# A change to a kernel

A Trainium2 kernel in raw Bass. Each change is traced through the code before it is run; then its result is given, and at the end why.

## The inputs

From the reference program:

~~~python
D_MODEL = 1024
BATCH = 1
SEQ = 512
DEPTH = 2
DEC_BATCH = 8
DEC_SEQ = 1
PAST_LEN = 1024
PAGE_SIZE = 128
N_HEADS = 16
QK_NOPE = 64
QK_ROPE = 32
V_HEAD = 64
Q_LORA = 384
KV_LORA = 256
ROPE_THETA = 10000.0
ATTN_SCALE = (QK_NOPE + QK_ROPE) ** -0.5
Q_BLOCK = 128
POOL_WINDOWS = (2, 4, 8, 16)
N_POOL_GROUPS = len(POOL_WINDOWS)
POOL_GROUP_WIDTH = D_MODEL // N_POOL_GROUPS
POOL_CTX = max(POOL_WINDOWS) - 1
N_EXPERTS = 16
N_EXPERT_GROUPS = 4
EXPERTS_PER_GROUP = N_EXPERTS // N_EXPERT_GROUPS
TOP_K = 2
D_EXPERT = 512
N_MIXERS = 2
N_MLA_LAYERS = (DEPTH + 1) // 2
N_POOL_LAYERS = DEPTH // 2
ALPHA = (2 * DEPTH) ** 0.25
BETA = (8 * DEPTH) ** -0.25
LN_EPS = 1e-5
RMS_EPS = 1e-6
kernel_name = 'mla_pool_hybrid_shared_router_moe_deepnorm_step'
~~~

The reference program's inputs, by name, type and shape:

~~~text
x_prompt: float32 [1, 512, 1024]
x_sample: float32 [8, 1, 1024]
cache_ckv: float32 [1, 80, 128, 256]
cache_krope: float32 [1, 80, 128, 32]
state_pool: float32 [1, 8, 15, 1024]
page_table: int32 [8, 8]
w_dq: float32 [1, 1024, 384]
g_q: float32 [1, 384]
w_uq: float32 [1, 384, 1536]
w_dkv: float32 [1, 1024, 288]
g_kv: float32 [1, 256]
w_uk: float32 [1, 256, 16, 64]
w_uv: float32 [1, 256, 16, 64]
w_o: float32 [1, 1024, 1024]
w_pool: float32 [1, 4, 256, 256]
pool_scale: float32 [1, 1024]
w_router: float32 [1024, 16]
router_bias: float32 [16]
w_gate: float32 [2, 16, 1024, 512]
w_up: float32 [2, 16, 1024, 512]
w_down: float32 [2, 16, 512, 1024]
ln1_g: float32 [2, 1024]
ln1_b: float32 [2, 1024]
ln2_g: float32 [2, 1024]
ln2_b: float32 [2, 1024]
~~~

## The kernel

This version passes the check below. Parts that the changes do not touch are left out, as marked.

~~~python
from contextlib import ExitStack
import numpy as np
import concourse.bass as bass
from concourse import mybir
D = 1024
SEQ = 512
DB = 8
TOK = SEQ + DB
P = 128
NT = SEQ // P + 1
KD = D // P
H, NOPE, ROPE, VH = 16, 64, 32, 64
PAIRS = H // 2
QL, KVL = 384, 256
MQ, MKV = QL // P, KVL // P
HQ = NOPE + ROPE
PAGE, NPAGES, NPHYS = 128, 8, 80
PAST = PAGE * NPAGES
BATCHES = DB // 2
# ... lines 20 to 22 left out
CTX = 15
# ... lines 24 to 28 left out
HALF = TOK // 2
# ... lines 30 to 41 left out
def constants():
    parts, place, at = [], {}, 0
# ... lines 44 to 48 left out
        place[name] = (at, dims or a.shape[1:])
# ... lines 50 to 74 left out
        for ab in range(2):
# ... lines 76 to 78 left out
    band_s = np.zeros((DB * CTX, 4, DB), np.float32)
    own_s = np.zeros((DB, 4, DB), np.float32)
# ... lines 81 to 111 left out
def build(nc, t, consts_shape, place):
    ctx = ExitStack()
    with ctx:
# ... lines 115 to 119 left out
        X = sb("X", [P, NT, D])
        gb = sb("gb", [P, 4, D])
        held = consts_shape[1] - LATE
        C = sb("C", [P, held])
# ... lines 124 to 126 left out
        arena = sb("arena", [P, 15152])
        PS = ctx.enter_context(nc.psum_tensor("PS", [P, 4096], F32))
        def view(buf, off, *dims):
            n = int(np.prod(dims))
            ap = buf[:, off:off + n]
            if len(dims) == 2:
                return ap.rearrange("p (a b) -> p a b", a=dims[0])
            if len(dims) == 3:
                return ap.rearrange("p (a b c) -> p a b c", a=dims[0], b=dims[1])
            return ap
        def const(name):
            off, dims = place[name]
# ... lines 139 to 142 left out
        def bank(b, *dims, off=0):
            return view(PS, 512 * b + off, *(dims or (512,)))
        ident, ones, before = const("ident"), const("ones"), const("before")
        rope_q, cos_k, sin_k = const("rope_q"), const("cos_k"), const("sin_k")
        causal, own_sample = const("causal"), const("own_sample")
        band, band_s, own_s = const("band"), const("band_s"), const("own_s")
        slot0, slot_over, steps = const("slot0"), const("slot_over"), const("steps")
        before_e, earlier, prefer = const("before_e"), const("earlier"), const("prefer")
# ... lines 151 to 156 left out
        R0, R1 = ring
        wo = view(R0, 0, KD, D)
        V = [view(R0, 8192, 4, P), view(R0, 8192 + 512, 4, P)]
        kraw = view(R0, 8192, NT, ROPE)
        krot = view(R0, 8192 + 160, NT, ROPE)
        gkv = view(R0, 8192 + 320, KVL)
        rtmp = view(R0, 8192 + 576, 4, 80)
        rq = view(R0, 8192 + 900, TOK)
        sqj = view(R0, 8192 + 1420, KVL)
        kdup = view(R0, 8192 + 1680, NT, 4, ROPE)
        wdq = view(R1, 0, KD, QL)
        wdkv = view(R1, 3072, KD, KVL + ROPE)
# ... lines 169 to 173 left out
        wuk = view(R1, 8280, MKV, P)
        qT = [view(R1, 8536, TOK), view(R1, 9056, TOK)]
        kT = [view(R1, 9576, SEQ), view(R1, 10088, SEQ)]
        osb = view(R1, 10600, 4, P)
        ckp = [[view(R1, 4096 * slot + 2048 * ab, NPAGES, KVL) for ab in range(2)] for slot in range(3)]
        krp = view(R0, 10240, 2 * DB, P)
        zero_src = view(R1, 11264, D)
        oT = view(arena, 0, PAIRS, TOK)
# ... lines 182 to 188 stand in the diff
        olat = view(arena, 9472, MKV, DB, H)
        kpT = [[view(arena, 7168 + 1024 * c, PAST) for c in range(MKV)], [view(R0, 8192 + 1024 * c, PAST) for c in range(MKV)]]
        krT = [view(C, place["rope_q"][0] + 256 * ab, 2, P) for ab in range(2)]
        ps_s = view(arena, 9728, 512 + DB)
        psT_s = view(arena, 10248, 4, P)
        psT_new = view(arena, 10760, P)
        qb = [view(arena, 10888 + 192 * a, 3, 2, 32) for a in range(2)]
        wuv = view(arena, 11328, MKV, D)
        cq = view(arena, 13376, MQ, TOK)
        qs = view(arena, 7000, PAIRS, 16)
        qr = view(arena, 14936, DB, H)
        xe = [view(arena, 768 * s, CAP // 32, D // 4) for s in range(2)]
        xeT = [view(arena, 2048 + 768 * s, KD, CAP) for s in range(2)]
        sg = [view(arena, 3584 + 384 * s, KF, CAP) for s in range(2)]
        h = [view(arena, 4352 + 384 * s, KF, CAP) for s in range(2)]
        ys = [view(arena, 5120 + 1024 * s, D) for s in range(2)]
        yT = view(arena, 7168, KD, CAP)
        ya = [view(arena, at, D) for at in (7168, 8192, 5120)]
        yb = [view(arena, at, D) for at in (9216, 10240, 6144)]
        yl = [(ya[i], yb[i]) for i in range(3)] + [(view(arena, at, D), view(arena, at + D, D)) for at in (2048, 0)]
        diag = view(arena, 13104, NT - 1, 2, P)
        sum_at = (0, 2, 6, 4)
        state = view(arena, 0, D)
# ... lines 212 to 239 left out
        s_mneg, s_sum, s_inv = view(small, 60, 1), view(small, 61, 1), view(small, 62, 1)
# ... lines 241 to 244 left out
        onat = view(arena, 13376, KVL)
        qz = view(arena, 13632, DB, 4, 32)
        fold4, fold2 = view(arena, 14656, P), view(arena, 14656 + P, 64)
        s_min, s_other, s_total = view(small, 63, 1), view(small, 64, 1), view(small, 65, 1)
        page_ids = ids[:, 0:64]
# ... lines 250 to 259 left out
        page_ld = [sem(f"page_ld{s}") for s in range(3)]
        kr_ld, fold_ld = sem("kr_ld"), sem("fold_ld")
# ... lines 262 to 280 left out
        ql_ps, qb_set, tp_ps, sc_ps, new_masked, smin_set, sexp_set, sinv_set = (
            sem(n) for n in ("ql_ps", "qb_set", "tp_ps", "sc_ps", "new_masked", "smin_set",
                             "sexp_set", "sinv_set"))
        tp_ev = [sem("tp_ev_dve"), sem("tp_ev_act")]
        spT_ps, spT_ev, pv_ps, onat_set, ol_ps, ol_ev, uv_ps, uv_ev = (
            sem(n) for n in ("spT_ps", "spT_ev", "pv_ps", "onat_set", "ol_ps", "ol_ev", "uv_ps", "uv_ev"))
        mix_ps = sem("mix_ps")
        ln_z, ln_out = ([sem(f"{n}_{L}") for L in range(2)] for n in ("ln_z", "ln_out"))
# ... lines 289 to 297 left out
            two = ("wg_ld", "wu_ld", "wd_ld", "xe_ld", "y_st", "gate_ps", "up_ps", "down_ps")
            one = ("xeT_set", "sg_set", "h_set", "yT_set", "back_ps", "y_set")
            return {n: [sem(f"{n}{s}_{L}") for s in range(2)] for n in two} | {n: sem(f"{n}_{L}") for n in one}
        S = [expert_sems(0), expert_sems(1)]
        block = ctx.enter_context(nc.Block())
# ... lines 303 to 319 stand in the diff
                eng.sem_inc(passed, 1)
        @block.sync
        def _(sp):
            sp.dma_start(C[:, 0:P], t["consts"][:, 0:P]).then_inc(x_ld[0], 16)
            for i in range(4):
                sp.dma_start(X[:, i, :], t["x_prompt"][0, P * i:P * (i + 1), :]).then_inc(x_ld[i], 16)
            sp.dma_start(X[0:DB, 4, :], t["x_sample"][:, 0, :]).then_inc(x_ld[4], 16)
            sp.dma_start(wdq, t["w_dq"][0].rearrange("(k p) n -> p k n", p=P)).then_inc(wdq_ld, 16)
            sp.dma_start(C[:, P:], t["consts"][:, P:held]).then_inc(c_ld, 16)
# ... lines 329 to 332 left out
            sp.dma_start(page_ids[0:1, :], t["page_table"].rearrange("b n -> (b n)").unsqueeze(0)).then_inc(pt_ld, 16)
            def load_pair(j):
                sp.dma_start(wqn, t["w_uq"][0].rearrange("(m p) n -> p m n", p=P)[:, :, bass.ds(2 * HQ * j, 2 * HQ)]
                             ).then_inc(wqn_ld, 16)
                sp.dma_start(wuk, t["w_uk"][0].rearrange("(m p) h d -> p m (h d)", p=P)[:, :, bass.ds(P * j, P)]
# ... lines 338 to 349 left out
            for i in range(4):
                sp.dma_start(t["o_ckv_p"][0, 0, P * i:P * (i + 1), :], ckv[:, i, :]).then_inc(latent_st, 16)
                sp.dma_start(t["o_kr_p"][0, 0, P * i:P * (i + 1), :], krot[:, i, :]).then_inc(latent_st, 16)
            sp.dma_start(t["o_ckv_s"][0, :, 0, :], ckv[0:DB, 4, :]).then_inc(latent_st, 16)
            sp.dma_start(t["o_kr_s"][0, :, 0, :], krot[0:DB, 4, :]).then_inc(latent_st, 16)
            sp.dma_start(t["o_pool_s"][0, :, 0:CTX - 1, :], t["state_pool"][0, :, 1:CTX, :]).then_inc(out_st, 16)
# ... lines 356 to 361 left out
            with sp.Fori(2, PAIRS) as j:
# ... lines 363 to 365 left out
                sp.dma_start(xs[bass.ds(ZSTEP * CAP * (j - 2), ZSTEP * CAP), :].rearrange("(a p) d -> p a d", p=CAP),
# ... lines 367 to 369 left out
            sp.wait_ge(pv_ps, 1)
            load_pages(sp, 0, 0, page_ld[0])
            load_pages(sp, 0, 1, page_ld[0])
            sp.dma_start(view(arena, 14656, LATE), t["consts"][:, held:]).then_inc(fold_ld, 16)
            load_pages(sp, 1, 0, page_ld[1])
            load_pages(sp, 1, 1, page_ld[1])
# ... lines 376 to 383 stand in the diff
                    sp.wait_ge(*gate_free)
                sp.dma_start(wg[s], t["w_gate"][L, bass.ds(e, 1), :, :].rearrange("a (p k) f -> p (a k) f", p=P)
                             ).then_inc(q["wg_ld"][s], 16)
                if up_free:
                    sp.wait_ge(*up_free)
                sp.dma_start(wu[s], t["w_up"][L, bass.ds(e, 1), :, :].rearrange("a (p k) f -> p (a k) f", p=P)
# ... lines 390 to 392 left out
                sp.dma_start(wd[s], t["w_down"][L, bass.ds(e, 1), :, :].rearrange("a (k p) d -> p (a k) d", p=P)
                             ).then_inc(q["wd_ld"][s], 16)
            for L in range(2):
                q = S[L]
                if L == 0:
                    load_expert(0, 0, 1, gate_free=(pv_ps, BATCHES + 1))
                    load_expert(0, 1, 0, gate_free=(mix_ps, NT), down_free=(lg_ps, 1))
                else:
# ... lines 401 to 403 left out
                    sp.dma_start(state[0:DB * CTX, :], t["state_pool"][0].rearrange("b c d -> (b c) d")).then_inc(st_ld, 16)
# ... lines 405 to 408 left out
                    sp.dma_start(t["o_pool_p"][0, 0, :, :], X[P - CTX:P, 3, :]).then_inc(pool_out, 16)
                    sp.dma_start(t["o_pool_s"][0, :, CTX - 1, :], X[0:DB, 4, :]).then_inc(pool_out, 16)
# ... lines 411 to 418 left out
            sp.dma_start(t["o_y_s"][:, 0, :], X[0:DB, 4, :]).then_inc(out_st, 16)
            for i in range(4):
                sp.wait_ge(ln_out[1], NT + i + 2)
                sp.dma_start(t["o_y_p"][0, P * i:P * (i + 1), :], X[:, i, :]).then_inc(out_st, 16)
# ... lines 423 to 425 left out
        def _(pe):
# ... lines 427 to 582 left out
            pe.wait_ge(kr_ready, 3)
            pair(0, 0, False, True)
            with pe.Fori(0, PAIRS // 2 - 1) as u:
                pair(2 * u + 1, 1, True, True)
                pair(2 * u + 2, 0, True, True)
# ... lines 588 to 603 stand in the diff
                if u == 3:
                    pe.wait_ge(kr_ld, 16 * NPAGES * (DB + 1))
                for n in range(10):
                    N = 10 * u + n
                    if n == 8:
# ... lines 609 to 616 stand in the diff
                            src = ckp[u % 3][ab][:, 4 * hf + a, P * c:P * (c + 1)]
                        else:
                            src = krp[:, 2 * (2 * u + n - 8) + a, :]
                        last = nc.tensor.transpose(bank(page_bank[N % 3], 4, P)[:, a, :], src, ident)
                    last.then_inc(tp_ps, 1)
            def score_pages(u):
                pe.wait_ge(tp_ev[0], 5 * u + 5)
                pe.wait_ge(tp_ev[1], 5 * u + 5)
                pe.wait_ge(qb_set, u + 1)
                for c in range(MKV):
# ... lines 627 to 629 left out
                for a in range(4):
                    for g in range(4):
                        nc.tensor.matmul(bank(0, 4, P)[32 * g:32 * g + 32, a, :], qz[:, 2 * u + g % 2, a, :],
                                         krT[g % 2][:, g // 2, :], start=False, stop=(a == 3))
                for c in range(3):
                    for g in range(4):
                        last = nc.tensor.matmul(bank(1, DB)[32 * g:32 * g + 32, :], qb[u % 2][:, c, g % 2, :], ckT[:, c, SEQ:TOK],
                                                start=(c == 0), stop=(c == 2))
                last.then_inc(sc_ps, 1)
            def weigh_pages(u):
# ... lines 640 to 657 stand in the diff
                    score_pages(u)
                    if u:
                        weigh_pages(u - 1)
                    if u < BATCHES - 1:
# ... lines 662 to 667 stand in the diff
                    nc.tensor.transpose(bank(6, P, off=256)[0:DB, :], ps_s[:, 512:512 + DB], ident).then_inc(spT_ps, 1)
                weigh_pages(BATCHES - 1)
                turn_latent_out(BATCHES - 1)
                pe.wait_ge(ol_ev, BATCHES)
                for j in range(PAIRS):
                    for c in range(MKV):
                        for at in (0, 64):
                            last = nc.tensor.matmul(bank(3, PAIRS, DB, 2, off=256)[at:at + 64, j, :, :],
                                                    wuv[:, c, P * j + at:P * j + at + 64], olat[:, c, :, 2 * j:2 * j + 2],
                                                    start=(c == 0), stop=(c == MKV - 1))
                last.then_inc(uv_ps, 1)
            def mix(L, i):
                n, b0 = rows_of(i), 2 * (i % 2)
                if i >= 2:
                    pe.wait_ge(ln_z[L], i - 1)
                if i == NT - 1:
                    for k in range(KD):
                        for g in range(4):
                            out = bank(0, 256)[32 * g:32 * g + n, :]
                            if L == 0:
                                last = nc.tensor.matmul(out, oT[:, k, SEQ:TOK], wo[:, k, 256 * g:256 * (g + 1)],
                                                        start=(k == 0), stop=(k == KD - 1))
                            elif k < 2:
                                last = nc.tensor.matmul(out, poolT[:, 2 * g + k, SEQ:TOK], wpool[:, 2 * g + k, :],
                                                        start=(k == 0), stop=(k == 1))
                elif L == 0:
                    for hf in range(2):
                        for k in range(KD):
                            last = nc.tensor.matmul(bank(b0 + hf)[0:n, :], oT[:, k, P * i:P * i + n],
                                                    wo[:, k, 512 * hf:512 * (hf + 1)], start=(k == 0), stop=(k == KD - 1))
                else:
                    for g in range(4):
                        for kk in range(2):
                            last = nc.tensor.matmul(view(PS, 512 * b0 + 256 * g, 256)[0:n, :],
                                                    poolT[:, 2 * g + kk, P * i:P * i + n], wpool[:, 2 * g + kk, :],
                                                    start=(kk == 0), stop=(kk == 1))
                last.then_inc(mix_ps, 1)
            def pool(i):
                pe.wait_ge(ln_out[0], NT + i + 1)
                if i < 4:
                    for g in range(2):
                        b = turn()
                        for c in range(4):
                            k = 4 * g + c
                            out = bank(b, 4, P)[:, c, :]
                            for at in (0, 64):
                                last = nc.tensor.matmul(out[at:at + 64, :], X[:, i, P * k + at:P * k + at + 64],
                                                        band[:, min(i, 1), k // 2, 0:P], start=True, stop=(i == 0))
                            for at in (0, 64) if i else ():
                                last = nc.tensor.matmul(out[at:at + 64, 0:CTX], X[:, i - 1, P * k + at:P * k + at + 64],
                                                        band[:, 1, k // 2, P:BAND], start=False, stop=True)
                        last.then_inc(turn_ps, 1)
                else:
                    b = turn()
                    pe.wait_ge(st_ld, 32)
                    for k in range(KD):
                        out = bank(b, KD, DB)[:, k, :]
                        nc.tensor.matmul(out, state[0:DB * CTX, P * k:P * (k + 1)], band_s[0:DB * CTX, k // 2, :],
                                         start=True, stop=False)
                        last = nc.tensor.matmul(out, X[0:DB, 4, P * k:P * (k + 1)], own_s[0:DB, k // 2, :],
                                                start=False, stop=True)
                    last.then_inc(turn_ps, 1)
            def router(L, i):
                n = rows_of(i)
                pe.wait_ge(ln_out[L], i + 1)
                for g in range(2):
                    transpose_x(i, g, turn()).then_inc(turn_ps, 1)
                pe.wait_ge(turn_ev, turns[0])
                if i == 0:
                    pe.wait_ge(lg_zero, L + 1)
                for k in range(KD):
                    for at in range(0, n, 64):
                        m = min(64, n - at)
                        last = nc.tensor.matmul(bank(6, NT, E)[at:at + m, i, :], xr[L][i][:, k, at:at + m], wr[:, k, :],
                                                start=(k == 0), stop=(k == KD - 1))
                if i == NT - 1:
                    last.then_inc(lg_ps, 1)
            def counts(L):
                pe.wait_ge(sel_set, L + 1)
                nc.tensor.matmul(bank(6, NT * E, off=128), before, r_sel, start=True, stop=True)
                last = nc.tensor.matmul(bank(6, NT * E, off=208), ones, r_sel, start=True, stop=True)
                last.then_inc(cnt_ps, 1)
            def experts(L):
                q = S[L]
                def turn_back(tl):
                    pe.wait_ge(q["yT_set"], 2 * tl + 2)
                    for m in range(KD):
                        last = nc.tensor.transpose(bank(4 + m // 4, 4, P)[0:CAP, m % 4, :], yT[:, m, :], ident)
                    last.then_inc(q["back_ps"], 1)
                def tile(u, s):
# ... lines 758 to 781 left out
                    def down(m, blocks):
                        for f in blocks:
                            for at in (0, 64):
                                last = nc.tensor.matmul(bank(4 + m // 4, 4, CAP)[at:at + 64, m % 4, :],
                                                        wd[w][:, f, P * m + at:P * m + at + 64], h[s][:, f, :],
# ... lines 787 to 798 left out
                nh = pe.value_load(n_half[0:1, 0:1], min_val=E // 2, max_val=TILES // 2)
                with pe.Fori(0, nh) as u:
                    for s in range(2):
                        tile(u, s)
                turn_back(2 * nh)
            pe.wait_ge(wo_ld, 16)
            pe.wait_ge(act_ev, 4 * PAIRS)
# ... lines 806 to 820 stand in the diff
            router(0, 4)
            counts(0)
            experts(0)
            pool_turns = []
            def residual(i):
                for hf in range(2):
                    nc.tensor.matmul(bank(sum_at[i] + hf), ident, X[:, i, 512 * hf:512 * (hf + 1)], start=True, stop=False)
            def weighed_rows(i):
                pe.wait_ge(last_gath[i], last_rows[i])
                for which in range(2):
                    for hf in range(2):
                        last = nc.tensor.matmul(bank(sum_at[i] + hf), diag[:, i, which, :], yl[i][which][:, 512 * hf:512 * (hf + 1)],
                                                start=False, stop=(which == 1))
# ... lines 834 to 837 left out
            def mix_pooled(i):
# ... lines 839 to 841 left out
                mix(1, i)
# ... lines 843 to 862 left out
        def _(pool_e):
# ... lines 864 to 873 left out
            def load_keys(half):
                for n in range(4):
                    page = pool_e.value_load(page_ids[0:1, bass.ds(4 * half + n, 1)], min_val=0, max_val=NPHYS - 1)
                    pool_e.dma_start(krp[:, bass.ds(half, 1), ROPE * n:ROPE * (n + 1)],
                                     t["cache_krope"][0, bass.ds(page, 1), :, :].rearrange("a p d -> p a d")).then_inc(kr_ld, 16)
            hold(pool_e, wqn_ld, 16)
            hold(pool_e, pt_ld, 16)
            copy_even()
            copy_odd()
            with pool_e.Fori(1, PAIRS) as j:
                hold(pool_e, wqn_ld, 16 * (j + 1))
                hold(pool_e, q_ps, 4 * j - 2)
                copy_even()
                hold(pool_e, q_ps, 4 * j)
                copy_odd()
                load_keys(j - 1)
            def shift(L, i):
                n = rows_of(i)
                if i == 0:
                    hold(pool_e, gb_ld[L][1], 32)
                hold(pool_e, ln_gam, i + 1)
# ... lines 895 to 902 stand in the diff
                q = S[L]
                hold(pool_e, idx_set, 2 * (L + 1))
                hold(pool_e, zero_st, 16 * (PAIRS - 1))
                hold(pool_e, ln_out[L], NT)
                for i in range(NT):
                    for idx in (idx_a, idx_b):
                        pool_e.indirect_dma_start(
                            xs[:, :], bass.IndirectOffsetOnAxis(ap=idx[0:rows_of(i), i:i + 1], axis=0),
                            X[0:rows_of(i), i, :], None).then_inc(scat, 16)
                hold(pool_e, scat, 160 * (L + 1))
                if L == 0:
                    hold(pool_e, q["xeT_set"], 1)
                    pool_e.dma_start(gb[:, 0, :], bcast(t["ln1_g"][1])).then_inc(gb_ld[1][0], 16)
                    pool_e.dma_start(gb[:, 1, :], bcast(t["ln1_b"][1])).then_inc(gb_ld[1][0], 16)
                hold(pool_e, tab_set, 2 * L + 2)
                nh = pool_e.value_load(n_half[0:1, 0:1], min_val=E // 2, max_val=TILES // 2)
                for s in range(2):
                    hold(pool_e, q["y_st"][s], 16 * nh + 16)
                def gather(i):
                    n, s = rows_of(i), i % 3
                    if i >= 3:
                        hold(pool_e, ln_z[L], NT + i - 2)
                    for idx, y in ((idx_a, ya), (idx_b, yb)):
                        pool_e.indirect_dma_start(y[s][0:n, :], None, yd[:, :],
                                                  bass.IndirectOffsetOnAxis(ap=idx[0:n, i:i + 1], axis=0)).then_inc(gath[s], 16)
# ... lines 928 to 947 left out
                if L == 0:
                    hold(pool_e, ln_out[0], 2 * NT)
                    pool_e.dma_start(gb[:, 2, :], bcast(t["ln2_g"][1])).then_inc(gb_ld[1][1], 16)
                    pool_e.dma_start(gb[:, 3, :], bcast(t["ln2_b"][1])).then_inc(gb_ld[1][1], 16)
        @block.scalar
        def _(act):
            act.wait_ge(kraw_zero, 1)
            for i in range(NT):
                act.wait_ge(xt_ps, 2 * i + 2)
                nc.scalar.activation(XT[:, 4:8, P * i:P * i + rows_of(i)], bank((2 * i + 1) % 4, 4, P)[:, :, 0:rows_of(i)],
                                     ACT.Copy).then_inc(xt_ev[1], 1)
            for n in range(2 * MQ):
                act.wait_ge(cq_copied, n + 1)
                part = (slice(None), n // 2, slice(HALF * (n % 2), HALF * (n % 2 + 1)))
                nc.scalar.activation(sq[part], cq[part], ACT.Square).then_inc(cq_squared, 1)
            act.wait_ge(c_ld, 16)
            for i in range(NT):
# ... lines 965 to 968 left out
                nc.scalar.activation(sqj[0:n, :], raw[:, 0:KVL], ACT.Square, accum_out=ss[0:n, i:i + 1]).then_inc(kv_ss, 1)
# ... lines 970 to 977 left out
            for i in range(NT):
                n = rows_of(i)
                act.wait_ge(ck_ps, i + 1)
                nc.scalar.activation(ckT[:, :, P * i:P * i + n], bank(6 + i % 2, 3, P)[:, :, 0:n], ACT.Copy).then_inc(ck_ev, 1)
            def take_v(odd, n):
                act.wait_ge(for_act, n)
                nc.scalar.activation(V[odd], bank(4, 4, P), ACT.Copy).then_inc(act_ev, 1)
            def take_k(j, n):
                act.wait_ge(for_act, n)
                nc.scalar.activation(kT[0][0:64, :], bank(7)[0:64, :], ACT.Copy)
                nc.scalar.activation(kT[1][64:128, :], bank(7)[64:128, :], ACT.Copy).then_inc(act_ev, 1)
                act.wait_ge(for_act, n + 1)
                nc.scalar.activation(wukT[:, bass.ds(j, 1), :], bank(4, 1, KVL), ACT.Copy).then_inc(act_ev, 1)
# ... lines 991 to 996 left out
            def take_probs(p, par, i):
                act.wait_ge(t_ps, 8 * p + 4 * par + 4 - i)
                nc.scalar.activation(probT[:, 1, 0:P * (i + 1)], bank(6, P * (i + 1)), ACT.Copy).then_inc(pt_ev[1], 1)
            def take_heads(p, n):
                act.wait_ge(for_act, n)
                nc.scalar.activation(oT[:, bass.ds(p, 1), 0:SEQ], bank(7, 1, SEQ), ACT.Copy).then_inc(act_ev, 1)
# ... lines 1003 to 1027 left out
            def take_turn(dst, src_dims, cols=None):
# ... lines 1029 to 1032 left out
                nc.scalar.activation(dst, src if cols is None else src[:, :, 0:cols], ACT.Copy).then_inc(turn_ev, 1)
            def deviation(L, which, k, i=None):
                i = k if i is None else i
                n = rows_of(i)
                act.wait_ge(ln_agg, 2 * NT * L + NT * which + k + 1)
                nc.scalar.activation(std[0:n, i:i + 1], mv[0:n, i, 1:2], ACT.Sqrt, bias=ln_eps[0:n, :]).then_inc(ln_std, 1)
# ... lines 1039 to 1044 left out
            def take_rows(L, i):
                for g in range(2):
                    take_turn(xr[L][i][:, 4 * g:4 * g + 4, 0:rows_of(i)], (4, P), rows_of(i))
            def experts(L):
# ... lines 1049 to 1064 left out
                for i in range(NT):
                    n = rows_of(i)
                    nc.scalar.activation(X[0:n, i, :], X[0:n, i, :], ACT.Copy, scale=ALPHA).then_inc(xscaled, 1)
                def store(tl, s, count):
                    act.wait_ge(q["back_ps"], tl + 2)
                    act.wait_ge(q["y_st"][s], count)
                    nc.scalar.activation(ys[s][0:CAP, 0:512], bank(4)[0:CAP, :], ACT.Copy).then_inc(q["y_set"], 1)
                    act.wait_ge(q["y_set"], 2 * tl + 4)
                    act.dma_start(yd[bass.ds(CAP * tl, CAP), :], ys[s][0:CAP, :]).then_inc(q["y_st"][s], 16)
                def tile(u, s, more):
                    tl = 2 * u + s
                    act.wait_ge(q["xeT_set"], tl + 1)
                    load_rows(s, bass.ds(CAP * (tl + 2), CAP))
# ... lines 1078 to 1082 left out
                    nc.scalar.activation(yT[:, 0:4, :], bank(4, 4, CAP), ACT.Copy).then_inc(q["yT_set"], 1)
# ... lines 1084 to 1089 left out
            def take_pages(u):
                for n in range(1, 10, 2):
                    act.wait_ge(tp_ps, 10 * u + n + 1)
                    if n < 8:
                        ab, c, hf = n // 4, n // 2 % 2, n % 2
                        ins = nc.scalar.activation(kpT[ab][c][:, 512 * hf:512 * (hf + 1)], bank(page_bank[(10 * u + n) % 3]), ACT.Copy)
                    else:
                        ins = nc.scalar.activation(krT[n - 8], bank(page_bank[(10 * u + n) % 3], 2, P), ACT.Copy)
# ... lines 1098 to 1104 stand in the diff
                    act.wait_ge(smin_set, u + 1)
                    nc.scalar.activation(ps_s, view(PS, 0, 512 + DB), ACT.Exp, scale=-1.0, bias=s_mneg, accum_out=s_sum
# ... lines 1107 to 1121 stand in the diff
            experts(0)
            for step in range(2 * NT + 1):
                if step < NT:
                    deviation(0, 1, step)
                if 2 <= step < NT + 2:
# ... lines 1127 to 1130 left out
                    else:
                        take_turn(poolT[:, :, SEQ:TOK], (KD, DB))
                if 4 <= step < NT + 4:
                    deviation(1, 0, step - 4)
                if step == 6:
                    act.wait_ge(ln_z[0], 2 * NT)
                if step >= 6:
                    take_rows(1, step - 6)
            experts(1)
            for k in range(NT):
                deviation(1, 1, k, (4, 0, 1, 2, 3)[k])
        @block.vector
        def _(dve):
# ... lines 1144 to 1166 left out
            for i in range(NT):
# ... lines 1168 to 1170 left out
                v.scalar_tensor_tensor(out=ckv[0:n, i, :], in0=bank(4 + i % 2, KVL)[0:n, :], scalar=krs[0:n, i:i + 1],
                                       in1=gkv[0:n, :], op0=ALU.mult, op1=ALU.mult).then_inc(kv_ready, 1)
# ... lines 1173 to 1220 left out
            def head_out(p, par):
# ... lines 1222 to 1225 left out
                v.tensor_tensor(osb[:, :, VH * par:VH * (par + 1)], bank(3, 4, VH, off=256 * par),
                                rinv[:, 4 * par:4 * par + 4].unsqueeze(2).to_broadcast([P, 4, VH]), ALU.mult).then_inc(o_ev, 1)
# ... lines 1228 to 1238 left out
            with dve.Fori(0, PAIRS - 1) as p:
                pair(p, True)
            pair(PAIRS - 1, False)
            def set_qb(u):
                v.tensor_copy(qb[u % 2][:, 0:MKV, :, 0:H], qlat[:, :, 2 * u:2 * u + 2, :])
                v.tensor_copy(qb[u % 2][:, MKV, :, 0:H], qr[:, 2 * u:2 * u + 2, :]).then_inc(qb_set, 1)
            def take_pages(u):
                for n in range(0, 10, 2):
                    dve.wait_ge(tp_ps, 10 * u + n + 1)
                    if n < 8:
                        ab, c, hf = n // 4, n // 2 % 2, n % 2
                        ins = v.tensor_copy(kpT[ab][c][:, 512 * hf:512 * (hf + 1)], bank(page_bank[(10 * u + n) % 3]))
                    else:
                        ins = v.tensor_copy(krT[n - 8], bank(page_bank[(10 * u + n) % 3], 2, P))
# ... lines 1253 to 1259 stand in the diff
                    set_qb(u + 1)
                dve.wait_ge(sc_ps, u + 1)
                link(v.tensor_tensor(bank(1, DB), bank(1, DB), own_sample[:, u, :], ALU.add))
                link(v.tensor_reduce(s_min, view(PS, 0, 512 + DB), AXX, ALU.min))
                link(v.tensor_copy(s_other[first, :], s_min[second, :]))
# ... lines 1265 to 1268 left out
                if u < BATCHES - 1:
                    take_pages(u + 1)
                dve.wait_ge(spT_ps, u + 1)
                v.tensor_copy(psT_s, bank(2, 4, P))
                v.tensor_copy(psT_new[0:DB, :], bank(6, P, off=256)[0:DB, :]).then_inc(spT_ev, 1)
# ... lines 1274 to 1276 left out
                if u:
                    dve.wait_ge(onat_set, u)
                link(v.reciprocal(s_inv[first, :], s_total[first, :]))
                link(v.tensor_copy(s_inv[second, :], s_inv[first, :]))
            def samples():
                v.memset(qz, 0.0)
                v.memset(qb[0], 0.0)
                link(v.memset(qb[1], 0.0))
# ... lines 1285 to 1300 stand in the diff
                    part = slice(64 * e, 64 * e + 64)
                    ins = v.tensor_copy(oT[part, :, SEQ:TOK].unsqueeze(3), bank(3, PAIRS, DB, 2, off=256)[part, :, :, e:e + 1])
                ins.then_inc(uv_ev, 1)
            def stats(L, which, i):
                n = rows_of(i)
                k = NT * which + i + 1
                x = X[0:n, i, :]
                if which == 0:
                    dve.wait_ge(mix_ps, NT * L + i + 1)
                    if i < NT - 1:
                        v.scalar_tensor_tensor(out=x, in0=x, scalar=ALPHA, in1=view(PS, 1024 * (i % 2), D)[0:n, :],
                                               op0=ALU.mult, op1=ALU.add).then_inc(ln_z[L], 1)
                    else:
                        for g in range(4):
                            part = X[0:n, i, 256 * g:256 * (g + 1)]
                            ins = v.scalar_tensor_tensor(out=part, in0=part, scalar=ALPHA,
                                                         in1=bank(0, 256)[32 * g:32 * g + n, :], op0=ALU.mult, op1=ALU.add)
                        ins.then_inc(ln_z[L], 1)
                else:
                    s = i % 3
                    dve.wait_ge(gath[s], 32 * ((L if s == 2 else 2 * L) + i // 3 + 1))
                    dve.wait_ge(xscaled, NT * L + i + 1)
                    link(v.scalar_tensor_tensor(out=x, in0=ya[s][0:n, :], scalar=ca[0:n, i:i + 1], in1=x,
                                                op0=ALU.mult, op1=ALU.add))
                    v.scalar_tensor_tensor(out=x, in0=yb[s][0:n, :], scalar=cb[0:n, i:i + 1], in1=x,
                                           op0=ALU.mult, op1=ALU.add).then_inc(ln_z[L], 1)
                dve.wait_ge(ln_z[L], k)
                for c in range(2):
# ... lines 1329 to 1338 stand in the diff
                link(v.scalar_tensor_tensor(out=x, in0=x, scalar=mv[0:n, i, 0:1], in1=gains, op0=ALU.subtract, op1=ALU.mult))
                dve.wait_ge(ln_std, 2 * NT * L + k)
                link(v.reciprocal(rstd[0:n, i:i + 1], std[0:n, i:i + 1]))
                v.scalar_tensor_tensor(out=x, in0=x, scalar=rstd[0:n, i:i + 1], in1=offsets, op0=ALU.mult, op1=ALU.add
                                       ).then_inc(ln_out[L], 1)
            def spread(L, i):
# ... lines 1345 to 1347 left out
                v.tensor_scalar(nmr[0:n, i:i + 1], mv[0:n, i, 0:1], rstd[0:n, i:i + 1], -1.0, ALU.mult, ALU.mult).then_inc(ln_rstd, 1)
            def gain(L, i):
# ... lines 1350 to 1353 left out
                v.tensor_tensor(X[0:n, i, :], X[0:n, i, :], gb[0:n, 2, :], ALU.mult).then_inc(ln_gam, 1)
            def route(L):
# ... lines 1356 to 1394 left out
                v.tensor_scalar(r_sel[:, 64:80], r_sel[:, 64:80], real_row, None, ALU.mult).then_inc(sel_set, 1)
# ... lines 1396 to 1448 left out
            def experts(L):
# ... lines 1450 to 1464 left out
                def tile(u, s, more):
# ... lines 1466 to 1472 left out
                    v.tensor_tensor(h[s][:, 0:KF - 1, :], sg[s][:, 0:KF - 1, :], bank(2 + s, KF, CAP)[:, 0:KF - 1, :], ALU.mult
                                    ).then_inc(q["h_set"], 1)
                    dve.wait_ge(q["up_ps"][s], 2 * u + 2)
                    v.tensor_tensor(h[s][:, KF - 1, :], sg[s][:, KF - 1, :], bank(6 + s, CAP), ALU.mult).then_inc(q["h_set"], 1)
# ... lines 1477 to 1479 left out
                tile(0, 1, True)
                with dve.Fori(1, nh) as u:
                    tile(u, 0, True)
                    tile(u, 1, True)
# ... lines 1484 to 1490 stand in the diff
            route(0)
            experts(0)
            v.memset(bank(6, NT * E), 0.0).then_inc(lg_zero, 1)
            dve.wait_ge(wp_ld, 16)
            dve.wait_ge(st_ld, 32)
            wp4 = wpool.rearrange("p (g k) d -> p g k d", g=4)
            v.tensor_tensor(wp4, wp4, pscale.rearrange("p (g d) -> p g d", g=4).unsqueeze(2).to_broadcast([P, 4, 2, 256]),
                            ALU.mult).then_inc(wp_ready, 1)
            for step in range(NT + 4):
                if step < NT:
                    norm(0, 1, step)
                if step >= 4:
                    if step - 4 == 3:
                        dve.wait_ge(pool_out, 32)
                    norm(1, 0, step - 4)
            route(1)
            dve.wait_ge(mix_ps, 2 * NT)
            for i in range(NT - 1):
                v.tensor_scalar(diag[:, i, 0, :], ident, ca[:, i:i + 1], None, ALU.mult)
                ins = v.tensor_scalar(diag[:, i, 1, :], ident, cb[:, i:i + 1], None, ALU.mult)
# ... lines 1511 to 1544 left out
def kernel(**inputs):
# ... lines 1546 to 1548 left out
    consts, place = constants()
# ... lines 1550 to 1559 left out
~~~

## The check

Each version is built for the chip and then run in the instruction-level simulator with its race detector on. The run must end, and the outputs must be finite and agree with the reference within bounds. A version can fail by a data race, a semaphore race, a deadlock, NaN or inf, wrong values, a read of memory that it has not written, or a refusal by the build. The simulator fills memory that was never written with NaN and refuses most reads of bytes that still belong to an earlier tile. The race detector takes semaphore waits and drains, with what follows from them, as order. Queue order serves between TensorE's matmuls and transposes, except in the row-tile case below; on another engine it does not order a compute instruction's write after an earlier compute instruction's read, whatever the distance. It also counts as data races, when nothing orders them, two engines on one PSUM bank and 32-partition quadrant, reads included; two matmuls from different row tiles of one tiling mode into one bank and quadrant; and two Pool instructions in which different Q7 cores both read or both write the same 16 partitions, the cores being counted from each operand's start partition. A wait on an engine's compute instruction covers its earlier compute instructions. Most reads of SBUF or PSUM bytes last written under another tensor's name are refused, padding included.

## Change 1, to the kernel above

~~~diff
--- before.py
+++ after.py
@@ -182,7 +182,7 @@
         ckv = view(arena, 4160, NT, KVL)
         ckT = view(arena, 5440, 3, TOK)
         XT = view(arena, 7168, KD, TOK)
-        xr = [[view(R0, 8192, KD, P), view(R0, 9216, KD, P), view(R0, 8192, KD, P), view(arena, 9728, KD, P), view(R0, 8192, KD, P)],
+        xr = [[view(R0, 8192, KD, P), view(R0, 9216, KD, P), view(R0, 8192, KD, P), view(C, place["rope_q"][0] + 512, KD, P), view(R0, 8192, KD, P)],
               [view(arena, 7168 + 1024 * (i % 2), KD, P) for i in range(NT)]]
         wukT = view(arena, 7168, PAIRS, KVL)
         qlat = view(arena, 9216, MKV, DB, H)
@@ -303,17 +303,19 @@
         def bcast(row, n=P):
             return row.unsqueeze(0).to_broadcast([n] + list(row.shape))
         turn_bank = [4, 5, 7]
-        page_bank = [4, 5, 3]
+        page_bank = [4, 5, 7]
         def score(i):
             return bank((2, 2, 1, 0)[i], P * (i + 1), off=256 if i == 0 else 0)
         def scored(i):
             return min(4 - i, 4) if i > 1 else 4
-        def load_pages(eng, u, ab, landed):
+        def load_pages(eng, u, ab, landed, free=None):
+            at = (2 * u + ab) * NPAGES
+            pages = [eng.value_load(page_ids[0:1, at + n:at + n + 1], min_val=0, max_val=NPHYS - 1) for n in range(NPAGES)]
+            if free:
+                eng.wait_ge(*free)
             for n in range(NPAGES):
-                at = (2 * u + ab) * NPAGES + n
-                page = eng.value_load(page_ids[0:1, at:at + 1], min_val=0, max_val=NPHYS - 1)
-                eng.dma_start(ckp[u % 3][ab][:, n, :], t["cache_ckv"][0, bass.ds(page, 1), :, :].rearrange("a p d -> (a p) d")
-                              ).then_inc(landed, 16)
+                eng.dma_start(ckp[u % 3][ab][:, n, :],
+                              t["cache_ckv"][0, bass.ds(pages[n], 1), :, :].rearrange("a p d -> (a p) d")).then_inc(landed, 16)
         def hold(eng, s, value):
             eng.wait_ge(s, value)
             if not isinstance(value, int):
@@ -376,8 +378,7 @@
             sp.wait_ge(zero_st, 16 * (PAIRS - 1))
             load_pages(sp, 2, 0, page_ld[2])
             load_pages(sp, 2, 1, page_ld[2])
-            sp.wait_ge(pv_ps, 2)
-            load_pages(sp, 3, 0, page_ld[0])
+            load_pages(sp, 3, 0, page_ld[0], (pv_ps, 2))
             def load_expert(L, e, s, gate_free=None, up_free=None, down_free=None):
                 q = S[L]
                 if gate_free:
@@ -588,16 +589,15 @@
             pair(PAIRS - 1, 1, True, False)
             turn_heads(PAIRS - 1)
             def latent_q():
-                pe.wait_ge(ln_z[0], 4)
                 for j in range(PAIRS):
                     for c in range(MKV):
                         for at in (0, 64):
-                            last = nc.tensor.matmul(bank(3, MKV, PAIRS, 16)[at:at + 64, c, j, :],
+                            last = nc.tensor.matmul(bank(7, MKV, PAIRS, 16)[at:at + 64, c, j, :],
                                                     wukT[:, j, P * c + at:P * c + at + 64], qs[:, j, :], start=True, stop=True)
                 last.then_inc(ql_ps, 1)
             def fold_rope():
                 pe.wait_ge(fold_ld, 16)
-                nc.tensor.matmul(bank(2, P), fold4, qr.rearrange("p b h -> p (b h)"), start=True, stop=True
+                nc.tensor.matmul(bank(7, P, off=256), fold4, qr.rearrange("p b h -> p (b h)"), start=True, stop=True
                                  ).then_inc(ql_ps, 1)
             def turn_pages(u):
                 pe.wait_ge(page_ld[u % 3], 32 * NPAGES if u < 3 else 48 * NPAGES)
@@ -609,8 +609,6 @@
                         pe.wait_ge(kr_ld, 16 * NPAGES * DB)
                     if N >= 3:
                         pe.wait_ge(tp_ev[(N - 3) % 2], (N - 3) // 2 + 1)
-                    elif N == 2:
-                        pe.wait_ge(qb_set, 1)
                     for a in range(4 if n < 8 else 2):
                         if n < 8:
                             ab, c, hf = n // 4, n // 2 % 2, n % 2
@@ -640,18 +638,20 @@
                 pe.wait_ge(spT_ev, u + 1)
                 if u:
                     pe.wait_ge(ol_ev, u)
+                else:
+                    pe.wait_ge(ln_z[0], 4)
                 for a in range(4):
                     for g in range(4):
-                        last = nc.tensor.matmul(bank(7, KVL)[32 * g:32 * g + 32, :], psT_s[:, a, 32 * g:32 * g + 32],
+                        last = nc.tensor.matmul(bank(3, KVL)[32 * g:32 * g + 32, :], psT_s[:, a, 32 * g:32 * g + 32],
                                                 ckp[u % 3][g % 2][:, 4 * (g // 2) + a, :], start=(a == 0), stop=(a == 3 and g >= 2))
                 for g in range(2):
-                    last = nc.tensor.matmul(bank(7, KVL)[32 * g:32 * g + 32, :], psT_new[0:DB, 32 * g:32 * g + 32], ckv[0:DB, 4, :],
+                    last = nc.tensor.matmul(bank(3, KVL)[32 * g:32 * g + 32, :], psT_new[0:DB, 32 * g:32 * g + 32], ckv[0:DB, 4, :],
                                             start=False, stop=True)
                 last.then_inc(pv_ps, 1)
             def turn_latent_out(u):
                 pe.wait_ge(onat_set, u + 1)
                 for c in range(MKV):
-                    last = nc.tensor.matmul(bank(7, MKV, 64, off=256)[:, c, :], onat[:, P * c:P * (c + 1)], fold2, start=True, stop=True)
+                    last = nc.tensor.matmul(bank(3, MKV, 64, off=256)[:, c, :], onat[:, P * c:P * (c + 1)], fold2, start=True, stop=True)
                 last.then_inc(ol_ps, 1)
             def samples():
                 for u in range(BATCHES):
@@ -662,6 +662,8 @@
                         turn_pages(u + 1)
                     if u:
                         turn_latent_out(u - 1)
+                    if u == BATCHES - 1:
+                        router(0, 3)
                     pe.wait_ge(sexp_set, u + 1)
                     for a in range(4):
                         nc.tensor.transpose(bank(2, 4, P)[:, a, :], ps_s[:, P * a:P * (a + 1)], ident)
@@ -806,15 +808,15 @@
             pe.sem_inc(pv_ps, 1)
             pe.wait_ge(router_ld, 32)
             mix(0, 0)
-            for i in range(1, 4):
+            for i in range(1, 3):
                 mix(0, i)
                 router(0, i - 1)
             latent_q()
             fold_rope()
+            mix(0, 3)
+            pe.wait_ge(qb_set, 1)
+            router(0, 2)
             turn_pages(0)
-            pe.wait_ge(tp_ev[0], 5)
-            pe.wait_ge(tp_ev[1], 5)
-            router(0, 3)
             samples()
             pe.wait_ge(uv_ev, 1)
             mix(0, 4)
@@ -895,8 +897,7 @@
                 nc.gpsimd.tensor_tensor(X[0:n, i, :], X[0:n, i, :], gb[0:n, 3, :], ALU.add).then_inc(ln_out[L], 1)
             for half in range(PAIRS - 1, 2 * DB):
                 load_keys(half)
-            hold(pool_e, pv_ps, 2)
-            load_pages(pool_e, 3, 1, kr_ld)
+            load_pages(pool_e, 3, 1, kr_ld, (pv_ps, 2))
             hold(pool_e, uv_ps, 1)
             pool_e.dma_start(wpool, t["w_pool"][0].rearrange("g (k p) d -> p (g k) d", p=P)).then_inc(wp_ld, 16)
             for L in range(2):
@@ -1098,7 +1099,7 @@
                     ins.then_inc(tp_ev[1], 1)
             def take_latent_out(u):
                 act.wait_ge(ol_ps, u + 1)
-                nc.scalar.activation(olat[:, :, 2 * u:2 * u + 2, :], bank(7, MKV, 2, 32, off=256)[:, :, :, 0:H], ACT.Copy
+                nc.scalar.activation(olat[:, :, 2 * u:2 * u + 2, :], bank(3, MKV, 2, 32, off=256)[:, :, :, 0:H], ACT.Copy
                                      ).then_inc(ol_ev, 1)
             def samples():
                 for u in range(BATCHES):
@@ -1107,15 +1108,19 @@
                                          ).then_inc(sexp_set, 1)
                     if u < BATCHES - 1:
                         take_pages(u + 1)
+                    if u == 0:
+                        deviation(0, 0, 3)
                     if u:
                         take_latent_out(u - 1)
+                    if u == BATCHES - 2:
+                        take_rows(0, 3)
                 take_latent_out(BATCHES - 1)
             deviation(0, 0, 0)
-            for i in range(1, 4):
+            for i in range(1, 3):
                 take_rows(0, i - 1)
                 deviation(0, 0, i)
+            take_rows(0, 2)
             take_pages(0)
-            take_rows(0, 3)
             samples()
             deviation(0, 0, 4)
             take_rows(0, 4)
@@ -1253,7 +1258,7 @@
                     ins.then_inc(tp_ev[0], 1)
             def latent_out(u):
                 dve.wait_ge(pv_ps, u + 2)
-                v.tensor_scalar(onat, bank(7, KVL), s_inv, None, ALU.mult).then_inc(onat_set, 1)
+                v.tensor_scalar(onat, bank(3, KVL), s_inv, None, ALU.mult).then_inc(onat_set, 1)
             def sample_pair(u):
                 first, second = slice(0, 64), slice(64, P)
                 if u < BATCHES - 1:
@@ -1285,16 +1290,19 @@
                 dve.wait_ge(ql_ps, 1)
                 for c in range(MKV):
                     ins = v.tensor_copy(qlat[:, c, :, :].rearrange("p b (j e) -> p j e b", e=2),
-                                        bank(3, MKV, PAIRS, 16)[:, c, :, :].rearrange("p j (e b) -> p j e b", e=2))
+                                        bank(7, MKV, PAIRS, 16)[:, c, :, :].rearrange("p j (e b) -> p j e b", e=2))
                 link(ins)
                 dve.wait_ge(ql_ps, 2)
                 for a in range(4):
                     part = slice(32 * a, 32 * a + 32)
-                    v.tensor_copy(qz[part, :, a, 0:H], bank(2, DB, H)[part, :, :])
+                    v.tensor_copy(qz[part, :, a, 0:H], bank(7, DB, H, off=256)[part, :, :])
                 set_qb(0)
+                stats(0, 0, 3)
                 take_pages(0)
                 for u in range(BATCHES):
                     sample_pair(u)
+                    if u == 0:
+                        norm(0, 0, 3, summed=True)
                 latent_out(BATCHES - 1)
                 dve.wait_ge(uv_ps, 1)
                 for e in range(2):
@@ -1329,10 +1337,11 @@
                     ins = v.bn_stats(bn[0:n, i, 6 * c:6 * c + 6], X[0:n, i, 512 * c:512 * (c + 1)])
                 link(ins)
                 v.bn_aggr(mv[0:n, i, :], bn[0:n, i, :]).then_inc(ln_agg, 1)
-            def norm(L, which, i):
+            def norm(L, which, i, summed=False):
                 n, k = rows_of(i), NT * which + i + 1
                 x, gains, offsets = X[0:n, i, :], gb[0:n, 2 * which, :], gb[0:n, 2 * which + 1, :]
-                stats(L, which, i)
+                if not summed:
+                    stats(L, which, i)
                 if i == 0:
                     dve.wait_ge(gb_ld[L][which], 32)
                 dve.wait_ge(ln_agg, 2 * NT * L + k)
@@ -1484,7 +1493,7 @@
                 rows_back(2 * nh - 1, 1, 16 * nh)
             dve.wait_ge(act_ev, 4 * PAIRS)
             v.memset(bank(6, NT * E), 0.0).then_inc(lg_zero, 1)
-            for i in range(4):
+            for i in range(3):
                 norm(0, 0, i)
             samples()
             norm(0, 0, 4)
~~~

### Trace

1. The diff, hunk by hunk.
- `xr[0][3]` moves from arena 9728 to `C`, at `rope_q` + 512, 1024 words long.
- `page_bank` changes from [4, 5, 3] to [4, 5, 7]. `load_pages` reads its eight page numbers first, then takes an optional wait `free`.
- SP: the `pv_ps` 2 wait becomes the `free` of `load_pages(sp, 3, 0, ...)`.
- PE: `latent_q` loses `ln_z[0]` 4 and writes bank 7 instead of 3. `fold_rope` writes bank 7 at column 256 instead of bank 2.
- PE: `turn_pages` loses its `qb_set` wait at N == 2.
- PE: `weigh_pages` and `turn_latent_out` move from bank 7 to 3; `weigh_pages(0)` gains `ln_z[0]` 4.
- PE: `router(0, 3)` moves into `samples` at u = 3. The main order becomes mix 0 to 2 with routers 0 and 1, `latent_q`, `fold_rope`, `mix(0, 3)`, `qb_set` 1, `router(0, 2)`, `turn_pages(0)`.
- Pool: the same `free` form for `load_pages(pool_e, 3, 1, ...)`.
- ACT: `take_latent_out` reads bank 3; `deviation(0, 0, 3)` goes to u = 0 and `take_rows(0, 3)` to u = 2.
- DVE: `onat` from bank 3, `qlat` and `qz` from bank 7, `stats(0, 0, 3)` inside `samples`, `norm(0, 0, 3, summed=True)` after `sample_pair(0)`.

2. `load_pages`. For u = 3, ab = 0, `at` is 56 and the ids 56 to 63 are read; for ab = 1 `at` is 56 + 8 = 64?
Correction by the formula: `(2 * u + ab) * NPAGES` gives 48 for ab = 0 and 56 for ab = 1, ending at 63, inside `page_ids` (0:64). The wait on `pv_ps` 2 still stands before the DMAs. Eight register values are live at once per call; the register budget is not printed, so nothing is decided there.

3. `xr[0][3]` in `C`. `krT` covers `rope_q` + 0 to 511, and the new view starts at 512, so these two are disjoint. Which constants lie from 512 to 1535 depends on `constants()`, whose lines are left out. Whether `own_sample`, read again at u = 3, lies there cannot be read from the printed code.

4. Bank 7 before `latent_q`. Is it free? `pe.wait_ge(act_ev, 4 * PAIRS)` stands before the mixes, so the prefill head copies out of bank 7 are done. Routers 0 and 1 use `turn()` banks 4, 5, 7, and each router ends its transposes with `pe.wait_ge(turn_ev, turns[0])`, so ACT has emptied them. For `qs` and `qr`, any DVE write before the norms is covered by `router(0, 1)` waiting on `ln_out[0]` 2. The entry to bank 7 is closed.

5. Bank 7 between `latent_q` and `fold_rope`. `latent_q` fills `bank(7, MKV, PAIRS, 16)`: 2 × 8 × 16 = 256 columns, 0 to 255, all 128 partitions, and its last matmul does `then_inc(ql_ps, 1)`, so `ql_ps` = 1. `fold_rope` then does `pe.wait_ge(fold_ld, 16)` and one matmul into `bank(7, P, off=256)`: columns 256 to 383, all four quadrants, raising `ql_ps` to 2. The bytes are disjoint and the finished `latent_q` data survives the cleared bits.

Is any reader of bank 7 awake at that moment? DVE has `dve.wait_ge(ql_ps, 1)`, then for c in 0, 1 a `tensor_copy` from `bank(7, MKV, PAIRS, 16)[:, c, :, :]`. Only after `link(ins)` comes `dve.wait_ge(ql_ps, 2)`. So at `ql_ps` = 1 DVE may start reading bank 7 on all quadrants while PE issues the `fold_rope` matmul into bank 7 on all quadrants.

Does anything order them? For matmul before read, DVE would need `ql_ps` 2 ahead of the copies; it waits for 1. For read before matmul, PE would need a DVE increment after the copies; its only wait in `fold_rope` is `fold_ld`, a DMA from SP issued after `pv_ps` 1, which says nothing about DVE. `qb_set` 1 comes after the copies, but PE waits on it only after `mix(0, 3)`, later than `fold_rope`. The pair is unordered both ways. Before the change the two were in banks 3 and 2, so this wait split was harmless.

The Trainium skill's PSUM page says two engines on one bank and quadrant collide even at disjoint columns, and that the hardware does not arbitrate. The check counts this pair as a data race.

6. Remaining PE order. `mix(0, 3)` writes banks 2 and 3 after `ln_z[0]` 2; `mix(0, 1)`'s banks 2 and 3 were consumed by then. `stats(0, 0, 3)` waits `mix_ps` 4 and raises `ln_z[0]` to 4. `turn_pages(0)` first touches bank 7 after `qb_set` 1, which follows DVE's reads of bank 7, so the dropped N == 2 wait is replaced. `router(0, 2)` is also behind `qb_set`.

7. Bank 2 and bank 3 in `samples`. The u = 0 probability transposes into bank 2 come after `score_pages(0)`, which waits `tp_ev[0]` 5. DVE raises that after `stats(0, 0, 3)` read banks 2 and 3, so the order holds. `weigh_pages(0)` also waits `ln_z[0]` 4 for bank 3. For u = 1 to 3, `ol_ev` u covers the previous reads of bank 3.

8. Does `router(0, 3)` deadlock? ACT, at u = 2, ends in `take_rows(0, 3)`. PE reaches the router at u = 3 after `score_pages(3)` (`tp_ev` 20, both raised at ACT's and DVE's u = 2), `weigh_pages(2)` (`ol_ev` 2, raised by `take_latent_out(1)` just before `take_rows`) and `turn_latent_out(2)` (`onat_set` 3, from DVE). The lines with DVE's inner call of `latent_out` are left out. They must lie before its `spT_ps` wait, since the PE code makes `spT_ps` u + 1 come after `turn_latent_out(u - 1)`. `latent_out(2)` itself needs only `pv_ps` 4, not ACT. `ln_out[0]` 4 comes from `norm(0, 0, 3)` after `sample_pair(0)`, whose `ln_std` 4 comes from ACT's u = 0 `deviation`, whose `ln_agg` 4 comes from `stats`. No cycle is visible.

Banks 4, 5, 7 at that point were emptied, by `tp_ev` 20. Bank 6: DVE's `psT_new` read for u = 2 is covered by `spT_ev` 3 in `weigh_pages(2)`.

9. Weighing. The fault in step 5 holds on every schedule as a missing order: a PE write and DVE reads of bank 7 in the same quadrants, with no semaphore between them in either direction. It comes at the start of the sample path, before the `C` overlay of step 3 could matter. The forecast is a data race by PSUM bank conflict between `fold_rope` and the `qlat` copies.

Verdict before the run: it fails with a data race (chance of passing: 4 in 100).

### Result

The version failed with a data race.

~~~text
PsumBankConflict: PSUM bank conflict (core 0): DVE READ(PS) and the earlier PE WRITE(PS) both use PSUM bank 7, partitions 0-31, and nothing orders them: the earlier instruction is PE instruction #1046 and engine DVE is only synchronized with PE instructions through #1045.
Prior Instruction I-2102 :  PE Matmult wait:S[fold_ld]>=16 out=[dt.float32@PS_set+3840:[[4096, 128], [1, 128]]] in=[dt.float32@arena_set+14936:[[15152, 128], [1, 128]], dt.float32@arena_set+14656:[[15152, 128], [1, 128]]] start_tensor_calc=True stop_tensor_calc=True tile_size=(128, 128) tile_position=(0, 0)  update:S[ql_ps]++1
Current Instruction I-6097 : DVE TensorCopy wait:S[ql_ps]>=1 out=[dt.float32@arena_set+9216:[[15152, 128], [1, 16], [16, 8]]] in=[dt.float32@PS_set+3584:[[4096, 128], [1, 128]]] 
  Fil
~~~

## Trying a fix

Step 5 found it: I-2102, PE #1046, is the `fold_rope` matmul into bank 7; I-6097 is the first `qlat` copy, whose `ql_ps` 1 reaches only #1045, `latent_q`'s last matmul. The message is cut after "Fil". The copies must wait for `ql_ps` 2.

~~~diff
--- before.py
+++ after.py
@@ -1288,10 +1288,9 @@
                 v.memset(qb[0], 0.0)
                 link(v.memset(qb[1], 0.0))
-                dve.wait_ge(ql_ps, 1)
+                dve.wait_ge(ql_ps, 2)
                 for c in range(MKV):
                     ins = v.tensor_copy(qlat[:, c, :, :].rearrange("p b (j e) -> p j e b", e=2),
                                         bank(7, MKV, PAIRS, 16)[:, c, :, :].rearrange("p j (e b) -> p j e b", e=2))
                 link(ins)
-                dve.wait_ge(ql_ps, 2)
                 for a in range(4):
                     part = slice(32 * a, 32 * a + 32)
~~~

Both DVE readers of bank 7 now follow both PE writers, and `qb_set` 1 holds the next PE write until they end. No cycle appears: `fold_rope` needs only `fold_ld`, whose DMA follows `pv_ps` 1. The main risk is a hidden second fault, above all `xr[0][3]` covering constants in `C` still read later, since their layout is left out; the moved `router(0, 3)` is a smaller one. Chance of passing: 77 in 100.

The patched version passed the check.

The pass confirms that waiting for `ql_ps` 2 ahead of the `qlat` copies removes the reported race, and no second fault showed; the patched version was not run on a chip. The patch cures the fault. It gives up only the possible overlap of those copies with `fold_rope` and keeps the rest of the change. The printed code shows no other place with this slip to mend.

## Why change 1 failed

The rule that decides the case is that PSUM accesses by two engines need an order per bank and 32-partition quadrant, even at disjoint columns. It comes from the check, and the Trainium skill's PSUM page says the same. Before the change the two results sat in banks 3 and 2, which protected the early wait.

A chip can be harmed: that page reports `PSUM_COLLISION` and wrong read data when such accesses overlap. Whether they overlap here was not run.

The trace in hindsight. Step 5 decided it, and its pair and missing order hold. Step 2 has a false statement, "For u = 3, ab = 0, `at` is 56 and the ids 56 to 63 are read": (2 × 3 + 0) × 8 = 48, so the ids are 48 to 55; the step corrects the start itself in its next sentence. Step 3 left the `C` overlay open and step 8 inferred where the inner `latent_out` call lies, both on left-out lines, and the failing run settles neither. The patched version keeps the overlay, the eight page registers and the moved router, so its pass closes those doubts for the check, though not for a chip.

To carry over. When two PSUM results move into one bank, recheck every wait that releases a reader after the first: on trn2, if the reader and the second write are on different engines, the reader must wait for the second write too, or the second write must wait for the read to end, even at disjoint columns, unless their quadrants differ.
